# A change to a kernel

A Trainium2 kernel in raw Bass. Each change is traced through the code before it is run; then its result is given, and at the end why.

## The inputs

From the reference program:

~~~python
D_MODEL = 2048
BATCH = 1
SEQ = 256
DEPTH = 1
DIFF_HEADS = 8
DIFF_D = 64
NSA_HEADS = 8
NSA_KV = 2
NSA_GROUP = NSA_HEADS // NSA_KV
NSA_DK = 128
NSA_DV = 128
CMP_LEN = 32
CMP_STRIDE = 16
CMP_HIDDEN = 256
SLC_LEN = 64
SLC_TOPK = 16
WINDOW = 512
N_BUCKETS = 32
MAX_DISTANCE = 128
D_FF = 5632
CONV_W = 3
Q_BLOCK = 128
EPS = 1e-6
NEG = -1e30
FORCE = 1e30
TINY = 1e-30
DIFF_QK = DIFF_HEADS * 2 * DIFF_D
DIFF_V = DIFF_HEADS * 2 * DIFF_D
NSA_Q = NSA_HEADS * NSA_DK
NSA_K = NSA_KV * NSA_DK
NSA_V = NSA_KV * NSA_DV
N_GATES = NSA_HEADS * 3
SPLIT_SIZES = (DIFF_QK, DIFF_QK, DIFF_V, NSA_Q, NSA_K, NSA_V, NSA_K, NSA_V, NSA_K, NSA_V, N_GATES)
IN_COLS = 2 * DIFF_QK + DIFF_V + NSA_Q + 3 * (NSA_K + NSA_V) + N_GATES
MIX_WIDTH = DIFF_HEADS * 2 * DIFF_D + NSA_HEADS * NSA_DV
ATTN_WIDTH = D_MODEL // 2
HEAD_DIM = 64
N_Q_HEADS = ATTN_WIDTH // HEAD_DIM
N_KV_HEADS = 2
GROUP = N_Q_HEADS // N_KV_HEADS
KV_WIDTH = N_KV_HEADS * HEAD_DIM
WINDOW_2 = 128
BLOCK = 128
def setup_inputs(seed=0):
    out = dict(first_inputs(seed))
    for name, value in second_inputs(seed + 1).items():
        if name != "x":
            out[name + "_2"] = value
    return out
def setup_inputs(seed=0):
    import zlib
    import numpy as np
    out = dict(_drawn_inputs(seed))
    spreads = {}
    factors = {'lambda_q2': 8.0,
     'cmp_pos_k': 8.0,
     'conv_b': 5.884,
     'rnn_lb_logits_2': 8.0,
     'rnn_norm_gain_2': 3.908}
    for name, (base, spread) in spreads.items():
        noise = np.random.default_rng([zlib.crc32(name.encode()), seed]).standard_normal(out[name].shape)
        drawn = base * np.exp(spread * noise) if base else spread * noise
        out[name] = __import__('jax').numpy.asarray(drawn.astype(out[name].dtype))
    for name, factor in factors.items():
        out[name] = (out[name] * factor).astype(out[name].dtype)
    return out
~~~

## The kernel

This version passes the check below. Parts that the changes do not touch are left out, as marked.

~~~python
import math
import numpy as np
import concourse.bass as bass
from concourse import mybir
from contextlib import ExitStack
F32 = mybir.dt.float32
F32R = mybir.dt.float32r
I32 = mybir.dt.int32
ALU = mybir.AluOpType
ACT = mybir.ActivationFunctionType
AX = mybir.AxisListType
P = 128
D = 2048
S = 256
TT = S // P
KC = D // P
# ... lines 17 to 23 left out
NB_BUCKETS = 32
CMP_LEN, CMP_STRIDE, HID = 32, 16, 256
NC = (S - CMP_LEN) // CMP_STRIDE + 1
LAM_INIT = 0.8 - 0.6 * math.exp(0.0)
# ... lines 28 to 35 left out
SK = 384
# ... lines 37 to 41 left out
AHEAD = 3
# ... lines 43 to 121 left out
def buckets(d):
    half = NB_BUCKETS // 2
# ... lines 124 to 158 left out
def build(nc, w, out, scratch, roots):
# ... lines 160 to 162 left out
    def ev(name):
        if name not in sems:
            sems[name] = ctx.enter_context(nc.semaphore(name))
        return sems[name]
    with ctx:
# ... lines 168 to 173 left out
        ident = sb("ident", [P, P])
        grow = sb("grow", [P, D])
        cols = sb("cols", [P, 96])
# ... lines 177 to 181 left out
        half = sb("half", [P, 1])
# ... lines 183 to 186 left out
        actT = sb("actT", [P, KC, 2 * S], F32R, here)
        here.close()
        mixer1 = ExitStack()
        sb("actT_place1", [P, KC, 2 * S], F32R, mixer1)
# ... lines 191 to 194 left out
        DV = sb("DV", [P, TT, 1024], F32, mixer1)
# ... lines 196 to 199 left out
        work = sb("work", [P, 7 * SK], F32, mixer1)
# ... lines 201 to 207 left out
        ones = sb("ones", [P, P], F32, mixer1)
        gates = sb("gates", [P, TT, GATES], F32, mixer1)
        mixer1.close()
        scores = work[:, 0:2 * SK].rearrange("p (m k) -> p m k", m=2)
        probs = work[:, 2 * SK:3 * SK]
        probsT = work[:, 3 * SK:7 * SK].rearrange("p (a k) -> p a k", a=4)
        vecs = DV[:, 0, 0:6 * P].rearrange("p (r j) -> p r j", r=6)
        lamv = work[:, 0:256].rearrange("p (a c) -> p a c", a=4)
        tab = work[0:NB_BUCKETS, 512:528]
        hot = work[0:NB_BUCKETS, 1024:1024 + SK]
        urow = work[0:16, 2048:2048 + SK]
# ... lines 219 to 227 left out
        sb("actT_place2", [P, KC, 2 * S], F32R, mixer2)
# ... lines 229 to 241 left out
        far = win[:, 4096:4096 + SK]
        scores2 = win[:, 4480:4480 + 2 * SK].rearrange("p (a k) -> p a k", a=2)
        probsT2 = win[:, 5248:5248 + 2 * SK].rearrange("p (a k) -> p a k", a=2)
# ... lines 245 to 259 left out
        sb("actT_place", [P, KC, 2 * S], F32R, ffn)
# ... lines 261 to 269 left out
        PS = ctx.enter_context(nc.psum_tensor("PS", [P, 8, 512], F32))
# ... lines 271 to 275 left out
        GAIN = {"n1": 0, "n2": 16, "n3": 32, "n4": 48, "attn": 64, "subln": 72, "rnn": 73, "one": 74}
        C_LB = 76
        def gain_of(turn, c):
            if turn == "mix1":
                at = GAIN["subln"] if c < HD else GAIN["one"]
            elif turn == "mix2":
                at = GAIN["attn"] + c if c < 8 else GAIN["rnn"]
            else:
                at = GAIN[turn] + c
            return cols[:, at:at + 1]
        def src_of(turn, t, c):
            if turn == "mix1":
                return DV[:, t, c * P:(c + 1) * P]
            if turn == "mix2":
# ... lines 290 to 301 left out
        def tok_order(eng, name, tile, take, before, defer, extra, ahead, beside=None):
            g, pairs = G[name], PAIRS[name]
            T = g.tiles
            def one(i, b, base, prev):
                for j in range(T):
                    if not (b == 0 and j < AHEAD and prev is None and before is None):
# ... lines 308 to 313 left out
                    if prev is None and beside is not None and AHEAD <= j < AHEAD + 5:
                        beside(j - AHEAD)
# ... lines 316 to 343 left out
        def region1_width(n):
            if n >= IN1_TILES:
                return TILE
            kind, _, wd = IN1_BLOCKS[in1_block(n)[0]]
# ... lines 348 to 381 left out
        def _(sp):
            def tile_in(slot, n, src, dst):
                sp.wait_ge(ev("lo_done"), n + 1)
                sp.dma_start(dst, src).then_inc(ev(f"landed{slot}"), 16)
            def tok_block(name, i, b, base):
                m, k0 = WT[name]
                col, _, _, wd = place(name, i, b)
# ... lines 389 to 393 left out
            def tok(name):
                g = G[name]
                if PAIRS[name]:
                    with sp.Fori(0, PAIRS[name]) as i:
                        for b in range(2):
                            tok_block(name, i, b, i * (2 * g.tiles) + (g.first + b * g.tiles))
                for b in range(2 * PAIRS[name], g.blocks):
                    tok_block(name, None, b, g.first + b * g.tiles)
            def feat(name):
                m, c0, other, step = UP[name]
                with sp.Fori(0, G[name].blocks) as i:
                    for j in range(FT):
                        q, kh = j // (FT // 2), j % (FT // 2)
                        src = m[kh * FC * P:(kh + 1) * FC * P, bass.ds(i * step + (c0 + q * other), FW)]
# ... lines 408 to 416 stand in the diff
                    k, j = in1_block(n)
                    kind, col, wd = IN1_BLOCKS[k]
                    chunks = TC if kind == "tok" else FC
                    src = w["w_in"][0][chunks * j * P:chunks * (j + 1) * P, col:col + wd]
                else:
                    b, q = out1_tile(n)
                    chunks, wd, row = TC, NW, (TC * q + 8) % KC
                    src = w["w_out"][0][row * P:(row + TC) * P, b * NW:(b + 1) * NW]
# ... lines 425 to 439 left out
            tok("down2a")
            feat("up2b")
            tok("down2b")
            for k in range(PIECES):
                sp.wait_ge(ev("resid"), 3 * PIECES + k + 1)
                t, at = (0, slice(1024 * k, 1024 * k + 1024)) if k < 2 else (1, slice(512 * (k - 2), 512 * (k - 1)))
                sp.dma_start(out[0, t * P:(t + 1) * P, at], x[:, t, at]).then_inc(ev("stored"), 16)
# ... lines 447 to 454 stand in the diff
            for j in range(3):
                pool.dma_start(vecs[0:88, 2 + j, :], w["conv_w"][0, j].rearrange("(r f) -> r f", f=P)).then_inc(ev("more_vecs_in"), 16)
            pool.dma_start(vecs[0:88, 5, :], w["conv_b"][0].rearrange("(r f) -> r f", f=P)).then_inc(ev("more_vecs_in"), 16)
# ... lines 458 to 465 stand in the diff
            pool.wait_ge(ev("constants_set"), 1)
            def inv_sqrt(n, dst, src, k):
                pool.wait_ge(ev("var"), n)
                pool.tensor_tensor(dst, src, half[:, 0:1].broadcast_to((P, k)), ALU.pow).then_inc(ev("rstd"), 1)
            def root_rows(n, k):
                pool.wait_ge(ev("rstd"), n)
                for t in range(TT):
                    pool.dma_start(roots[t].rearrange("(p o) -> p o", o=1), small[:, 4 + t:5 + t]).then_inc(ev("roots_out"), 16)
                pool.wait_ge(ev("roots_out"), 16 * TT * k)
                if k > 1:
                    pool.wait_ge(ev("pre_scaled"), G["up2a"].acc)
# ... lines 477 to 480 left out
            pool.wait_ge(ev("urow"), 2)
            pool.dma_start(scratch, urow.rearrange("h (o k) -> h o k", o=1).broadcast_to((16, 16, SK))).then_inc(ev("scratch_out"), 16)
# ... lines 483 to 490 left out
            pool.wait_ge(ev("actlo_n1"), KC)
# ... lines 492 to 494 left out
            for at in range(0, P, 16):
                pool.dma_start(bias[at:at + 16, :, :], bass.AP(scratch.tensor, P - 1 - at, [[SK - 1, 16], [16 * SK, 16], [1, S]]))\
                    .then_inc(ev("bias_in"), 16)
            pool.wait_ge(ev("cols"), 1)
# ... lines 499 to 507 left out
            for j, nm in enumerate(("cmp_k_w2", "cmp_v_w2")):
                pool.dma_start(w2[:, j, :, :], w[nm][0].rearrange("(a p) n -> p a n", p=P)).then_inc(ev("w2_in"), 16)
# ... lines 510 to 549 left out
        def _(act):
            def first_tile(name, j):
# ... lines 552 to 555 left out
                nc.scalar.activation(whi[:, j % SPLITS, 0:wd], stage[:, j, 0:wd], ACT.Copy).then_inc(ev("hi_done"), 1)
# ... lines 557 to 568 left out
            def passage(name, nxt, turn, nth):
# ... lines 570 to 576 left out
                split_turned(turn, range(0, 8), TURN_BANK[turn])
                if nxt == "in2":
                    first_tile(nxt, 4)
                split_turned(turn, range(8, KC), TURN_BANK[turn])
                squares_of_x(nth, (1,))
            def tok(name, dst, before=None, defer=False, beside=None):
                g = G[name]
                junk = PS[:, 4 * (1 - g.turned):4 * (1 - g.turned) + 4, :]
                def tile(i, b, j, n):
# ... lines 586 to 589 left out
                    nc.scalar.activation(whi[:, s % SPLITS, 0:wd], stage[:, s % STAGES, 0:wd], ACT.Copy)\
                        .then_inc(ev("hi_done"), 1)
                def take(i, b):
# ... lines 593 to 604 left out
                    for t in range(TT):
                        last = nc.scalar.activation(dst[:, t, span(col, wd)], PS[:, 4 * g.turned + 2 * bank + t, 0:wd], ACT.Copy)
# ... lines 607 to 626 left out
            def split_turned(turn, chunks=range(KC), banks=range(8)):
                for c in chunks:
                    act.wait_ge(ev("turned_" + turn), c // 2 + 1)
                    nc.scalar.activation(actT[:, c, 0:S], PS[:, banks[c // 2], (c % 2) * S:(c % 2 + 1) * S], ACT.Copy,
                                         scale=gain_of(turn, c)).then_inc(ev("acthi_" + turn), 1)
            def feat(name, conv, before=None, beside=None):
                g = G[name]
                gT = gT1 if conv else gT2
                def tiles(i, js):
                    for j in js:
                        act.wait_ge(ev("tile_used"), used(i * FT + (g.first + j - SPLITS + 1)))
                        act.wait_ge(ev(f"landed{j}"), i * 16 + (g.first // STAGES + 1) * 16)
                        nc.scalar.activation(whi[:, j % SPLITS, :], stage[:, j, :], ACT.Copy).then_inc(ev("hi_done"), 1)
                        if beside is not None and isinstance(i, int) and i == 0:
                            beside(j - 4)
                def low_sums(i, s):
                    act.wait_ge(ev("tile_used"), used(i * FT + (g.first + FT)))
                    nc.scalar.activation(lowsum, PS[:, 4 * (s ^ g.turned):4 * (s ^ g.turned) + 4, S:2 * S], ACT.Copy).then_inc(ev("low_out"), 1)
# ... lines 645 to 657 left out
                def high_parts(i):
# ... lines 659 to 661 left out
                    nc.scalar.activation(gT[:, span(i * k, k), 0:S], post[:, 0:k, :], ACT.Copy).then_inc(ev("g_hi"), 1)
# ... lines 663 to 684 left out
                    if part == 0:
                        low_sums(g.blocks - 1, 1)
                    if part == 1 and conv:
                        first_tap(g.blocks - 1)
                    if part == 2:
                        gelu(g.blocks - 1)
                        high_parts(g.blocks - 1)
# ... lines 692 to 706 stand in the diff
                nc.scalar.activation(in1_dst(k), PS[:, b:b + 2, S:2 * S], ACT.Copy, scale=in1_root(k)).then_inc(ev("in1_low"), 1)
            def in1_tokens(k):
                act.wait_ge(ev("tile_used"), used(IN1_FIRST[k] + 8))
                act.wait_ge(ev("rstd"), 1)
                for t in range(TT):
                    nc.scalar.activation(in1_tok_dst(k)[:, t, :], PS[:, 2 * (k % 2) + t, 0:IN1_BLOCKS[k][2]], ACT.Copy,
                                         scale=small[:, 4 + t:5 + t])\
                        .then_inc(ev("in1_tok"), 1)
            def branch_exp(r):
                act.wait_ge(ev("branch_max"), r + 1)
                for q, (lo, hi) in enumerate(((0, P), (P, SK))):
# ... lines 718 to 720 left out
            def branch_turned(r):
# ... lines 722 to 724 left out
                nc.scalar.activation(probsT[:, r % 2, :], PS[:, 5, 0:SK], ACT.Copy).then_inc(ev("branch_pt_out"), 1)
            def branches_out(h):
                act.wait_ge(ev("branch_pv_mm"), 2 * h + 2)
                nc.scalar.activation(branch_out[:, h, :], PS[:, 6, 0:S], ACT.Copy).then_inc(ev("branch_o"), 1)
            def diff_exp(r):
                act.wait_ge(ev("diff_max"), r + 1)
                for m in range(2):
                    for q, (lo, hi) in enumerate(((0, P), (P, SK))):
# ... lines 733 to 736 left out
            def diff_turned(r):
# ... lines 738 to 742 left out
                nc.scalar.activation(probsT[:, r % 4, :], PS[:, 6, 0:SK], ACT.Copy).then_inc(ev("diff_pt_out"), 1)
# ... lines 744 to 751 left out
            def compressed_part(v):
                act.wait_ge(ev("cmp_used"), 8 * (v + 1))
                act.wait_ge(ev("blocks_done"), 9)
                nc.scalar.activation(part[:, v, :], PS[:, 7, 0:HID], ACT.Copy).then_inc(ev("part_out"), 1)
# ... lines 756 to 763 left out
            def compressed_turned(k):
                act.wait_ge(ev("pc_mm"), k + 1)
                nc.scalar.activation(pcT[:, k, :], PS[:, 7, S:2 * S], ACT.Copy).then_inc(ev("pc_out"), 1)
            def branch_high(i):
                act.wait_ge(ev("tile_used"), used(IN1_FIRST[-1] + i + 1))
                for h in (2 * i, 2 * i + 1):
                    act.wait_ge(ev("branch_sum"), h + 1)
                    nc.scalar.activation(actT[:, h, 0:S], branch_out[:, h, :], ACT.Copy).then_inc(ev("acthi_mix1"), 1)
            def diff_high(p):
                act.wait_ge(ev("tile_used"), used(IN1_FIRST[-1] + 4 + p + 1))
                act.wait_ge(ev("turned_mix1"), p + 1)
                for c in (2 * p, 2 * p + 1):
                    nc.scalar.activation(actT[:, HN + c, 0:S], PS[:, DIFF_BANK[p], c % 2 * S:(c % 2 + 1) * S], ACT.Copy,
# ... lines 777 to 785 left out
            for n in range(AHEAD, REGION1_TILES):
# ... lines 787 to 789 left out
                nc.scalar.activation(whi[:, n % SPLITS, 0:wd], stage[:, n % STAGES, 0:wd], ACT.Copy).then_inc(ev("hi_done"), 1)
# ... lines 791 to 838 left out
            def low_sums2(k):
                b = IN2_BANKS[k][0]
                act.wait_ge(ev("tile_used"), used(G["in2"].first + IN2_FIRST[k] + 4))
                nc.scalar.activation(feat_dst(k), PS[:, b:b + 2, S:2 * S], ACT.Copy,
                                     scale=64 ** -0.5 if FEAT_NO[k] < 4 else 1.0).then_inc(ev("in2_low"), 1)
            def tokens_out(k):
                act.wait_ge(ev("rstd"), 9)
                for t in range(TT):
# ... lines 847 to 850 left out
                    nc.scalar.activation(tok_dst(k)[:, t, :], PS[:, IN2_BANKS[k][t], 0:IN2_BLOCKS[k][2]], ACT.Copy,
# ... lines 852 to 867 left out
            def window_exp(s):
                act.wait_ge(ev("max2"), s + 1)
                for q, (lo, hi) in enumerate(((0, P), (P, SK))):
# ... lines 871 to 874 left out
            def window_turned(s):
# ... lines 876 to 878 left out
                nc.scalar.activation(probsT2[:, s % 2, :], PS[:, 5 + 2 * (s % 2), 0:SK], ACT.Copy).then_inc(ev("pt_out2"), 1)
# ... lines 880 to 884 left out
            def blocks_out():
                act.wait_ge(ev("level_out"), 5)
                for q in range(P // NARROW):
                    at = slice(q * NARROW, (q + 1) * NARROW)
                    last = nc.scalar.activation(attT[at, :, at], attC[at, :, :], ACT.Copy)
                last.then_inc(ev("att_out"), 1)
            def quarters_out():
                act.wait_ge(ev("level_mm"), 6)
                for half in range(2):
                    at = half * WIDE
                    last = nc.scalar.activation(attT[at:at + NARROW, :, at + NARROW:at + WIDE],
                                                PS[at:at + NARROW, 6, :].rearrange("p (r t) -> p r t", t=NARROW), ACT.Copy)
                last.then_inc(ev("att_out"), 1)
            def halves_out():
                act.wait_ge(ev("level_mm"), 7)
                for t in range(TT):
                    last = nc.scalar.activation(attT[:, :, :].rearrange("p (h t) c -> p t h c", t=TT)[0:WIDE, t, :, WIDE:P],
                                                PS[t * WIDE:(t + 1) * WIDE, 7, :].rearrange("p (h c) -> p h c", c=WIDE), ACT.Copy)
                last.then_inc(ev("att_out"), 1)
            def cross_out():
                act.wait_ge(ev("level_mm"), 8)
                nc.scalar.activation(crossT, PS[:, 5:7, :].rearrange("p a (h t) -> p (a h) t", t=P), ACT.Copy).then_inc(ev("cross_out"), 1)
            def o_out(g):
                act.wait_ge(ev("o_mm"), g + 1)
                src = PS[:, 6 - 2 * g:8 - 2 * g, :].rearrange("p a (r j) -> p (a r) j", j=P)
                nc.scalar.activation(o_rows[:, 8 * g:8 * g + 8, :], src, ACT.Copy)
# ... lines 911 to 913 left out
            for n in range(FIRST["in2"], IN2_TILES + AHEAD):
# ... lines 915 to 917 left out
                nc.scalar.activation(whi[:, n % SPLITS, 0:wd], stage[:, n % STAGES, 0:wd], ACT.Copy).then_inc(ev("hi_done"), 1)
# ... lines 919 to 941 left out
                if n in (89, 90):
                    split_turned("mix2", range(6 * (n - 89), 6 * (n - 88)), MIX2_BANK)
# ... lines 944 to 949 left out
            def last_chunks(j):
                if j == 2:
                    split_turned("mix2", range(12, KC), MIX2_BANK)
# ... lines 953 to 961 left out
        def _(dve):
# ... lines 963 to 1065 left out
            def mean_square(k, src, dst, count, ready, n):
                dve.wait_ge(ev(ready), n)
                nc.vector.tensor_scalar(dst, src, 1.0 / count, EPS, ALU.mult, ALU.add).then_inc(ev("var"), 1)
            def root_of_x(k, n):
                dve.wait_ge(ev("ssq"), k)
                me(nc.vector.tensor_reduce(small[:, 0:2], parts[:, :, 4:6], AX.X, ALU.add))
                nc.vector.tensor_scalar(small[:, 2:4], small[:, 0:2], 1.0 / D, EPS, ALU.mult, ALU.add).then_inc(ev("var"), 1)
# ... lines 1073 to 1077 left out
            def split_turned(turn, chunks=range(KC), banks=range(8)):
                for c in chunks:
                    dve.wait_ge(ev("acthi_" + turn), c // 2 * 2 + 2)
                    nc.vector.scalar_tensor_tensor(actT[:, c, S:2 * S], PS[:, banks[c // 2], (c % 2) * S:(c % 2 + 1) * S],
                                                   gain_of(turn, c), actT[:, c, 0:S].bitcast(F32),
                                                   ALU.mult, ALU.subtract).then_inc(ev("actlo_" + turn), 1)
            def first_parts(name):
                dve.wait_ge(ev("part"), 5 * NORMED[name] + 3)
                me(nc.vector.tensor_reduce(small[:, 22:24], parts[:, :, 0:3], AX.X, ALU.add))
                me(nc.vector.tensor_scalar(small[:, 22:24], small[:, 22:24], 1.0 / D, EPS, ALU.mult, ALU.add))
            def last_part(name, add, t, nxt=None):
# ... lines 1089 to 1102 left out
                if add:
                    me(weighed)
# ... lines 1105 to 1113 left out
            def passage(name, add, nxt, turn):
# ... lines 1115 to 1125 left out
                split_turned(turn, range(0, 8), TURN_BANK[turn])
                residual(name, 1, LAST)
                if nxt == "in2":
                    first_tile(nxt, 3)
                    split_turned(turn, range(8, 12), TURN_BANK[turn])
                    first_tile(nxt, 4)
                else:
                    first_tile(nxt, 2)
                    split_turned(turn, range(8, 12), TURN_BANK[turn])
                    first_tile(nxt, 3)
                split_turned(turn, range(12, KC), TURN_BANK[turn])
            def me(ins):
                then(dve, "dve", ins)
            def nothing():
                pass
            dve.sem_inc(ev("lo_done"), STAGES)
# ... lines 1142 to 1162 stand in the diff
            def lambdas():
                dve.wait_ge(ev("lam_in"), 64)
                dve.wait_ge(ev("cols"), 1)
                me(nc.vector.tensor_tensor(lamv[:, 0:2, :], lamv[:, 0:2, :], lamv[:, 2:4, :], ALU.mult))
                me(nc.vector.tensor_tensor(lbs[:, 32:40], cols[:, C_LB:C_LB + 8], cols[:, C_LB + 8:C_LB + 16], ALU.max))
                nc.vector.tensor_tensor(lbs[:, 0:8], cols[:, C_LB:C_LB + 8], lbs[:, 32:40], ALU.subtract)
                nc.vector.tensor_tensor(lbs[:, 8:16], cols[:, C_LB + 8:C_LB + 16], lbs[:, 32:40], ALU.subtract)
                nc.vector.tensor_reduce(small[:, 8:10], lamv[:, 0:2, :], AX.X, ALU.add).then_inc(ev("lam_dot"), 1)
            def lambdas_done():
                dve.wait_ge(ev("early_exp"), 1)
                me(nc.vector.tensor_tensor(small[:, 12:13], small[:, 11:12], small[:, 10:11], ALU.subtract))
                me(nc.vector.tensor_scalar(small[:, 12:13], small[:, 12:13], LAM_INIT, None, ALU.subtract))
                me(nc.vector.tensor_tensor(lbs[:, 32:40], lbs[:, 16:24], lbs[:, 24:32], ALU.add))
                me(nc.vector.reciprocal(lbs[:, 32:40], lbs[:, 32:40]))
                me(nc.vector.tensor_tensor(lbs[:, 32:40], lbs[:, 16:24], lbs[:, 32:40], ALU.mult))
                me(nc.vector.tensor_scalar(lbs[:, 40:48], lbs[:, 32:40], -1.0, 1.0, ALU.mult, ALU.add))
            def root_diagonal():
                dve.wait_ge(ev("rstd"), 1)
                dve.wait_ge(ev("ident_in"), 16)
                for t in range(TT):
                    nc.vector.tensor_scalar(rootd[:, t, :], ident[:, :], small[:, 4 + t:5 + t], None, ALU.mult).then_inc(ev("diag"), 1)
# ... lines 1184 to 1201 left out
            def with_bias(to, src, head):
                nc.vector.scalar_tensor_tensor(to[:, 0:P], src[:, 0:P], small[:, 4:5], bias[:, head, P:S], ALU.mult, ALU.add)
                return nc.vector.scalar_tensor_tensor(to[:, P:SK], src[:, P:SK], small[:, 5:6], bias[:, head, :], ALU.mult, ALU.add)
            def branch_front(r):
# ... lines 1206 to 1210 left out
                me(with_bias(scores[:, r % 2, :], PS[:, 4, :], HD + r // 2))
                nc.vector.tensor_reduce(stat[:, r % 2, 0:1], scores[:, r % 2, 0:P], AX.X, ALU.max, negate=True)
                nc.vector.tensor_reduce(stat[:, r % 2, 1:2], scores[:, r % 2, P:SK], AX.X, ALU.max, negate=True)\
                    .then_inc(ev("branch_max"), 1)
            def branch_weigh(r):
# ... lines 1216 to 1219 left out
                me(nc.vector.reciprocal(st[:, 8:10], st[:, 4:6]))
                me(nc.vector.tensor_tensor(wt, st[:, 8:10], gate[:, :, r // 2, 1 + r % 2], ALU.mult))
                nc.vector.tensor_scalar(scores[:, r % 2, 0:P], scores[:, r % 2, 0:P], wt[:, 0:1], None, ALU.mult)
                nc.vector.tensor_scalar(scores[:, r % 2, P:SK], scores[:, r % 2, P:SK], wt[:, 1:2], None, ALU.mult)\
                    .then_inc(ev("branch_probs"), 1)
            def diff_front(r):
# ... lines 1226 to 1230 left out
                nm = stat[:, r % 2, 0:4].rearrange("p (m q) -> p m q", q=2)
                for m in range(2):
                    last = with_bias(scores[:, m, :], PS[:, 4 + m, :], r)
                me(last)
                nc.vector.tensor_reduce(nm[:, :, 0], scores[:, :, 0:P], AX.X, ALU.max, negate=True)
                nc.vector.tensor_reduce(nm[:, :, 1], scores[:, :, P:SK], AX.X, ALU.max, negate=True).then_inc(ev("diff_max"), 1)
            def diff_weigh(r):
                dve.wait_ge(ev("diff_exp"), r + 1)
                st = stat[:, r % 2, :]
                me(nc.vector.reciprocal(st[:, 8:12], st[:, 4:8]))
                me(nc.vector.tensor_scalar(st[:, 10:12], st[:, 10:12], small[:, 12:13], None, ALU.mult))
                if r >= 1:
                    dve.wait_ge(ev("diff_pt_mm"), r)
                for q, (lo, hi) in enumerate(((0, P), (P, SK))):
                    last = nc.vector.tensor_scalar(probs[:, lo:hi], scores[:, 0, lo:hi], st[:, 8 + q:9 + q], None, ALU.mult)
                me(last)
                for q, (lo, hi) in enumerate(((0, P), (P, SK))):
# ... lines 1248 to 1270 left out
            def masked(src, k, op):
# ... lines 1272 to 1274 left out
                me(last)
# ... lines 1276 to 1282 left out
            def compressed_scores():
                dve.wait_ge(ev("keep_in"), 48)
                dve.wait_ge(ev("constants_set"), 3)
# ... lines 1286 to 1293 left out
                me(last)
                masked(pcs, 1, ALU.add)
                me(nc.vector.tensor_reduce(flat_c[:, 0, :], flat_p, AX.X, ALU.max))
                nc.vector.tensor_tensor(flat_p, flat_p, wide(0), ALU.subtract).then_inc(ev("cmp_shift"), 1)
            def compressed_probs():
                dve.wait_ge(ev("cmp_exp"), 1)
                masked(pcs, 0, ALU.mult)
                me(nc.vector.tensor_reduce(flat_c[:, 1, :], flat_p, AX.X, ALU.add))
                me(nc.vector.tensor_scalar(flat_c[:, 1, :], flat_c[:, 1, :], TINY, None, ALU.max))
                me(nc.vector.reciprocal(flat_c[:, 1, :], flat_c[:, 1, :]))
                me(nc.vector.tensor_tensor(cst[:, 2, :, :], cst[:, 1, :, :], gate[:, :, :, 0], ALU.mult))
# ... lines 1305 to 1321 left out
            for n in range(AHEAD, REGION1_TILES):
# ... lines 1323 to 1380 left out
            me(nc.vector.memset(pre[:, :, 0:2], 0.0))
# ... lines 1382 to 1421 left out
            def span_products(g):
                for e in range(6):
                    two = spans_of(e, 4 * g, 4).rearrange("p (b two) -> p b two", two=2)
                    me(nc.vector.tensor_tensor(spans_of(e + 1, 4 * g, 4), two[:, :, 0], two[:, :, 1], ALU.mult))
            def front2(s):
# ... lines 1427 to 1430 left out
                me(nc.vector.scalar_tensor_tensor(scores2[:, s % 2, :], far, slope, PS[:, 4 + 2 * (s % 2), 0:SK], ALU.mult, ALU.add))
                st = stat[:, s % 2, :]
                nc.vector.tensor_reduce(st[:, 0:1], scores2[:, s % 2, 0:P], AX.X, ALU.max, negate=True)
                me(nc.vector.tensor_reduce(st[:, 1:2], scores2[:, s % 2, P:SK], AX.X, ALU.max, negate=True))
                nc.vector.tensor_scalar(st[:, 0:2], st[:, 0:2], sinks[:, 1, s:s + 1], None, ALU.min).then_inc(ev("max2"), 1)
            def weigh2(s):
                dve.wait_ge(ev("exp2"), s + 1)
                st = stat[:, s % 2, :]
                me(nc.vector.tensor_tensor(st[:, 4:6], st[:, 4:6], st[:, 6:8], ALU.add))
                me(nc.vector.reciprocal(wsum[:, s % 4, :], st[:, 4:6]))
            def take_out2(s):
                dve.wait_ge(ev("pv_mm2"), s + 1)
                for t in range(TT):
                    last = nc.vector.tensor_scalar(wout[:, t, s * 64:(s + 1) * 64],
                                                   PS[:, 5 + 2 * (s % 2), SK + t * 64:SK + (t + 1) * 64], wsum[:, s % 4, t:t + 1], None, ALU.mult)
# ... lines 1446 to 1480 left out
                nc.vector.tensor_scalar(small[:, 18:20], small[:, 16:18], 1.0 / 1024, EPS, ALU.mult, ALU.add).then_inc(ev("var"), 1)
# ... lines 1482 to 1497 left out
            for n in range(FIRST["in2"], IN2_TILES + AHEAD):
# ... lines 1499 to 1506 left out
                if n == 22:
                    key_turned()
                    dve.wait_ge(ev("mix2_in"), 48)
                    me(nc.vector.tensor_scalar(sinks[:, 1, :], sinks[:, 0, :], -1.0, None, ALU.mult))
# ... lines 1511 to 1542 left out
                if n in (89, 90):
                    split_turned("mix2", range(6 * (n - 89), 6 * (n - 88)), MIX2_BANK)
# ... lines 1545 to 1548 left out
            def last_chunks(j):
                if j == 2:
                    split_turned("mix2", range(12, KC), MIX2_BANK)
# ... lines 1552 to 1565 left out
        def _(pe):
# ... lines 1567 to 1584 left out
            def turn_chunks(turn, cs, t=0):
                for c in cs:
                    o = PS[:, TURN_BANK[turn][c // 2], c % 2 * S:c % 2 * S + S]
                    at = slice(c * P, (c + 1) * P)
                    last = nc.tensor.transpose(o[:, t * P:(t + 1) * P], x[:, t, at], ident[:, :])
                    if t == 1 and c % 2:
                        last.then_inc(ev("turned_" + turn), 1)
            def passage(name, turn):
                n = NORMED[name]
                pe.wait_ge(ev("resid"), PIECES * n + 2)
                turn_chunks(turn, range(0, 10))
                pe.wait_ge(ev("resid"), PIECES * n + 3)
                turn_chunks(turn, range(0, 4), t=1)
                turn_chunks(turn, range(10, 12))
                pe.wait_ge(ev("resid"), PIECES * n + 4)
                turn_chunks(turn, range(4, 8), t=1)
                pe.wait_ge(ev("resid"), PIECES * n + 5)
                turn_chunks(turn, range(8, 12), t=1)
            def last_chunks(turn):
                n = {"n2": 0, "n3": 1, "n4": 2}[turn]
                pe.wait_ge(ev("actlo_" + turn), 4)
                turn_chunks(turn, range(12, KC))
                pe.wait_ge(ev("resid"), PIECES * n + 6)
                turn_chunks(turn, range(12, KC), t=1)
            def tok(name, lhs, up=None, turned=None, extra=None, between=None):
                g, pairs = G[name], PAIRS[name]
                T = g.tiles
                def one(i, b, base):
                    _, nb, bank, wd = place(name, i, b)
# ... lines 1614 to 1645 left out
            def feat(name, down=None, turned=None):
                g = G[name]
                def one(i, s):
# ... lines 1649 to 1652 left out
                    for j in range(FT):
# ... lines 1654 to 1656 left out
                        for c in range(FC):
# ... lines 1658 to 1664 left out
                            for f in range(2):
                                o = PS[:, 4 * (s ^ g.turned) + 2 * (j // (FT // 2)) + f, :]
                                at = slice(c * FW + f * P, c * FW + (f + 1) * P)
                                last = nc.tensor.matmul(o[:, S:2 * S], wlo[:, j % SPLITS, at], actT[:, k, 0:S],
                                                        start=False, stop=k == KC - 1)
                        last.then_inc(ev("tile_used"), 1)
                if turned is not None:
                    one(0, 0)
                    one(1, 1)
# ... lines 1674 to 1700 stand in the diff
                for j in range(4):
                    last = nc.tensor.transpose(PS[:, 6, j * P:j * P + 88], vecs[0:88, 2 + j, :], ident[0:88, 0:88])
                last.then_inc(ev("more_vecs_mm"), 1)
            def root_row_made():
                pe.wait_ge(ev("diag"), TT)
                pe.wait_ge(ev("constants_set"), 2)
                for t in range(TT):
                    last = nc.tensor.matmul(PS[:, 4, t * P:(t + 1) * P], ones[:, :], rootd[:, t, :], start=True, stop=True)
                last.then_inc(ev("row_mm"), 1)
            def in1_tile(n):
# ... lines 1711 to 1716 stand in the diff
                    if k - 2 in IN1_FEAT:
                        pe.wait_ge(ev("in1_join"), IN1_FEAT[k - 2] + 1)
                    else:
                        pe.wait_ge(ev("in1_tok"), 2 * IN1_TOK[k - 2] + 2)
                pe.wait_ge(ev("lo_done"), n + 1 + STAGES)
                if kind == "feat":
                    for c in range(FC):
# ... lines 1724 to 1727 left out
                        for f in range(2):
                            o, at = PS[:, bank + f, :], slice(c * FW + f * P, c * FW + (f + 1) * P)
                            last = nc.tensor.matmul(o[:, S:2 * S], wlo[:, s, at], actT[:, at_k, 0:S], start=False, stop=at_k == KC - 1)
# ... lines 1731 to 1733 left out
            def tok_tile(bank, s, wd, first):
                for c in range(TC):
                    at_k = first + c
                    h, l = whi[:, s, c * wd:(c + 1) * wd], wlo[:, s, c * wd:(c + 1) * wd]
                    for t in range(TT):
# ... lines 1739 to 1742 left out
                        last = nc.tensor.matmul(o, al, h, start=False, stop=at_k == KC - 1)
                return last
            def out1_here(n):
                b, q = out1_tile(n)
                if q == 0:
# ... lines 1748 to 1751 left out
                    if b == 3:
                        pe.wait_ge(ev("actlo_mix1"), KC)
# ... lines 1754 to 1796 left out
            def logits_turn():
                pe.wait_ge(ev("logits_out"), 1)
                for t in range(TT):
                    for g in range(NKV):
                        last = nc.tensor.transpose(PS[:, 7, t * S + g * P:t * S + (g + 1) * P], logitsT[:, g, t, :], ident[:, :])
                last.then_inc(ev("logits_mm"), 1)
            def compressed_turn(k):
# ... lines 1804 to 1806 left out
                for t in range(TT):
                    last = nc.tensor.transpose(PS[:, 7, S + t * P:S + (t + 1) * P],
                                               pcs[:, t, 4 * k:4 * k + 4, :].rearrange("p h c -> p (h c)"), ident[:, :])
# ... lines 1810 to 1817 left out
            def branch_scores(r):
# ... lines 1819 to 1825 left out
                nc.tensor.matmul(o[:, P:SK], q[:, P:S], k[:, 0:S], start=True, stop=True).then_inc(ev("branch_log_mm"), 1)
            def branch_turn(r):
# ... lines 1828 to 1830 left out
                for b in range(3):
                    last = nc.tensor.transpose(PS[:, 5, b * P:(b + 1) * P], scores[:, r % 2, b * P:(b + 1) * P], ident[:, :])
                last.then_inc(ev("branch_pt_mm"), 1)
            def branch_values(r):
# ... lines 1835 to 1843 left out
                nc.tensor.matmul(PS[:, 6, P:S], v[1], pt[:, S:SK], start=False, stop=kind == 1)\
# ... lines 1845 to 1858 left out
            def diff_turn(r):
# ... lines 1860 to 1864 left out
                for b in range(3):
                    last = nc.tensor.transpose(PS[:, 6, b * P:(b + 1) * P], probs[:, b * P:(b + 1) * P], ident[:, :])
# ... lines 1867 to 1882 left out
            def diff_chunks(k):
# ... lines 1884 to 1889 left out
                for c in range(4 * k, 4 * k + 4):
                    for t in range(TT):
                        at = c % 2 * S + t * P
                        last = nc.tensor.transpose(PS[:, DIFF_BANK[c // 2], at:at + P], src_of("mix1", t, c), ident[:, :])
# ... lines 1894 to 1939 left out
            def in2_tile(n):
                k, j = in2_block(n)
                kind, _, wd = IN2_BLOCKS[k]
# ... lines 1943 to 1957 left out
                if kind == "feat":
                    for c in range(FC):
# ... lines 1960 to 1963 left out
                        for f in range(2):
                            o, at = PS[:, banks[f], :], slice(c * FW + f * P, c * FW + (f + 1) * P)
                            last = nc.tensor.matmul(o[:, S:2 * S], wlo[:, s, at], actT[:, at_k, 0:S], start=False, stop=at_k == KC - 1)
                else:
                    for t in range(TT):
                        if t == 1 and j == 0 and k >= 14:
                            pe.wait_ge(ev("in2_tok"), 2 * TOK_NO[k - 1] + 1)
                        for c in range(TC):
# ... lines 1972 to 1977 left out
                            last = nc.tensor.matmul(o, al, h, start=False, stop=at_k == KC - 1)
# ... lines 1979 to 1981 left out
            def key_turn():
                pe.wait_ge(ev("kdup"), 1)
                pe.wait_ge(ev("actlo_n3"), KC)
# ... lines 1985 to 2141 left out
~~~

## The check

Each version is built for the chip and then run in the instruction-level simulator with its race detector on. The run must end, and the outputs must be finite and agree with the reference within bounds. A version can fail by a data race, a semaphore race, a deadlock, NaN or inf, wrong values, a read of memory that it has not written, or a refusal by the build. The simulator fills memory that was never written with NaN and refuses most reads of bytes that still belong to an earlier tile.

## Change 1, to the kernel above

~~~diff
--- before.py
+++ after.py
@@ -408,9 +408,9 @@
                         tile_in(j, i * FT + (G[name].first + j), src.rearrange("(c p) n -> p c n", p=P),
                                 stage[:, j, :].rearrange("p (c n) -> p c n", c=FC))
             sp.dma_start(ident[:, :], w["ident"]).then_inc(ev("ident_in"), 16)
-            for r0, nm, k in ((0, "pre_mix_norm", 16), (16, "pre_ffn_norm", 16), (32, "mix_pre_gain_2", 16),
-                              (48, "mlp_pre_gain_2", 16), (64, "attn_out_gain_2", 8), (72, "diff_subln", 1),
-                              (73, "rnn_norm_gain_2", 1)):
+            sp.dma_start(vecs[0:16, 0, :], w["pre_mix_norm"][0].rearrange("(r f) -> r f", f=P)).then_inc(ev("first_gain_in"), 16)
+            for r0, nm, k in ((16, "pre_ffn_norm", 16), (32, "mix_pre_gain_2", 16), (48, "mlp_pre_gain_2", 16),
+                              (64, "attn_out_gain_2", 8), (72, "diff_subln", 1), (73, "rnn_norm_gain_2", 1)):
                 sp.dma_start(vecs[r0:r0 + k, 0, :], w[nm][0].rearrange("(r f) -> r f", f=P)).then_inc(ev("vecs_in"), 16)
             for n in range(REGION1_TILES):
                 if n < IN1_TILES:
@@ -447,8 +447,11 @@
             sp.wait_ge(ev("stored"), 16 * PIECES)
         @block.gpsimd
         def _(pool):
+            pool.memset(ones[:, :], 1.0).then_inc(ev("constants_set"), 1)
+            pool.memset(half[:, :], -0.5).then_inc(ev("constants_set"), 1)
             pool.dma_start(tab, w["rel_bias"]).then_inc(ev("tab_in"), 16)
             pool.dma_start(hot, w["onehot"]).then_inc(ev("tab_in"), 16)
+            pool.wait_ge(ev("x1_in"), 16)
             pool.dma_start(vecs[74:90, 0, :], w["rnn_lb_logits_2"].rearrange("l (r f) -> (l r) f", f=P)).then_inc(ev("more_vecs_in"), 16)
             pool.dma_start(vecs[0:CMP_LEN, 1, :], w["cmp_pos_k"][0]).then_inc(ev("more_vecs_in"), 16)
             pool.dma_start(vecs[CMP_LEN:2 * CMP_LEN, 1, :], w["cmp_pos_v"][0]).then_inc(ev("more_vecs_in"), 16)
@@ -458,8 +461,6 @@
             pool.dma_start(stack[:, :], w["stack"]).then_inc(ev("keep_in"), 16)
             for j, nm in enumerate(("lambda_q1", "lambda_q2", "lambda_k1", "lambda_k2")):
                 pool.dma_start(lamv[:, j, :], w[nm][0:1, :].broadcast_to((P, 64))).then_inc(ev("lam_in"), 16)
-            pool.memset(half[:, :], -0.5).then_inc(ev("constants_set"), 1)
-            pool.memset(ones[:, :], 1.0).then_inc(ev("constants_set"), 1)
             pool.memset(pcs[:, :, :, :], 0.0).then_inc(ev("constants_set"), 1)
             pool.dma_start(keepc[:, 0, :, :], w["cmp_keep"]).then_inc(ev("keep_in"), 16)
             pool.dma_start(keepc[:, 1, :, :], w["cmp_drop"]).then_inc(ev("keep_in"), 16)
@@ -692,15 +693,17 @@
                 return tail
             act.sem_inc(ev("begun"), 1)
             for t in range(TT):
-                act.dma_start(x[:, t, :], w["x"][0, t * P:(t + 1) * P, :]).then_inc(ev("x_in"), 16)
+                act.dma_start(x[:, t, :], w["x"][0, t * P:(t + 1) * P, :]).then_inc(ev(f"x{t}_in"), 16)
+            act.wait_ge(ev("vecs_mm"), 1)
+            nc.scalar.activation(cols[:, 0:16], PS[:, 7, 0:16], ACT.Copy).then_inc(ev("gains"), 1)
             act.wait_ge(ev("gains"), 1)
-            split_turned("n1", range(8))
             for j in range(AHEAD):
+                split_turned("n1", range(4 * j, 4 * j + 4))
                 act.wait_ge(ev(f"landed{j}"), 16)
                 nc.scalar.activation(whi[:, j, :], stage[:, j, :], ACT.Copy).then_inc(ev("hi_done"), 1)
-                if j < 2:
-                    split_turned("n1", range(8 + 4 * j, 12 + 4 * j))
-            act.wait_ge(ev("x_in"), 32)
+            split_turned("n1", range(4 * AHEAD, KC))
+            act.wait_ge(ev("x0_in"), 16)
+            act.wait_ge(ev("x1_in"), 16)
             def in1_low_sums(k):
                 b = 2 * (k % 2)
                 act.wait_ge(ev("tile_used"), used(IN1_FIRST[k] + 4))
@@ -1142,21 +1145,21 @@
             dve.sem_inc(ev("acc_free"), 2)
             dve.sem_inc(ev("pre_done"), 2)
             dve.sem_inc(ev("g_lo"), 1)
-            dve.wait_ge(ev("urow_mm"), 1)
+            nc.vector.memset(cols[:, 74:75], 1.0)
             nc.vector.memset(urow[:, S:SK], NEG).then_inc(ev("urow"), 1)
-            nc.vector.tensor_copy(urow[:, 0:S], PS[0:16, 5, 0:S]).then_inc(ev("urow"), 1)
-            dve.wait_ge(ev("vecs_mm"), 1)
-            me(nc.vector.tensor_copy(cols[:, 0:74], PS[:, 7, 0:74]))
-            me(nc.vector.tensor_scalar(cols[:, 72:73], cols[:, 72:73], 1.0 - LAM_INIT, None, ALU.mult))
-            nc.vector.memset(cols[:, 74:75], 1.0).then_inc(ev("gains"), 1)
-            split_turned("n1", range(8))
+            dve.wait_ge(ev("gains"), 1)
             for j in range(AHEAD):
+                split_turned("n1", range(4 * j, 4 * j + 4))
+                if j == 0:
+                    dve.wait_ge(ev("urow_mm"), 1)
+                    nc.vector.tensor_copy(urow[:, 0:S], PS[0:16, 1, 0:S]).then_inc(ev("urow"), 1)
                 dve.wait_ge(ev("hi_done"), j + 1)
                 nc.vector.tensor_tensor(wlo[:, j, :], stage[:, j, :], whi[:, j, :].bitcast(F32), ALU.subtract).then_inc(ev("lo_done"), 1)
-                if j < 2:
-                    split_turned("n1", range(8 + 4 * j, 12 + 4 * j))
+            split_turned("n1", range(4 * AHEAD, KC))
             def other_vectors():
                 dve.wait_ge(ev("more_vecs_mm"), 1)
+                me(nc.vector.tensor_copy(cols[:, 16:74], PS[:, 7, 16:74]))
+                me(nc.vector.tensor_scalar(cols[:, 72:73], cols[:, 72:73], 1.0 - LAM_INIT, None, ALU.mult))
                 me(nc.vector.tensor_copy(cols[:, C_LB:C_LB + 16], PS[:, 7, 74:90]))
                 nc.vector.tensor_copy(convT[:, :, :], PS[:, 6, :].rearrange("p (j f) -> p j f", j=4)[:, :, 0:88])
                 nc.vector.tensor_copy(posT[:, :, :], PS[:, 7, 128:192].rearrange("p (v l) -> p v l", v=2)).then_inc(ev("cols"), 1)
@@ -1674,27 +1677,37 @@
                 with pe.Fori(1 if turned is not None else 0, g.blocks // 2) as r:
                     for s in range(2):
                         one(r * 2 + s, s)
-            def turn(name, ready, n):
-                for c in range(KC):
-                    if name == "n1" and c == 10:
-                        pe.wait_ge(ev("urow"), 2)
-                    if name == "n1" and c == 14:
-                        pe.wait_ge(ev("gains"), 1)
-                    for t in range(TT):
+            def keep_busy(out, count):
+                for _ in range(count):
+                    nc.tensor.matmul(out, ones[:, :], ones[:, :], start=True, stop=True)
+            def turn(name):
+                for t in range(TT):
+                    if t == 1:
+                        keep_busy(PS[:, 7, S + P:2 * S], 6)
+                    pe.wait_ge(ev(f"x{t}_in"), 16)
+                    for c in range(KC):
+                        if t == 0 and c == 14:
+                            pe.wait_ge(ev("gains"), 1)
                         at = (c % 2) * S + t * P
                         last = nc.tensor.transpose(PS[:, c // 2, at:at + P], src_of(name, t, c), ident[:, :])
-                    if c % 2:
-                        last.then_inc(ev("turned_" + name), 1)
+                        if t == 1 and c % 2:
+                            last.then_inc(ev("turned_" + name), 1)
             pe.sem_inc(ev("tile_used"), SPLITS)
+            pe.wait_ge(ev("constants_set"), 1)
+            keep_busy(PS[:, 6, 0:P], 28)
+            pe.wait_ge(ev("ident_in"), 16)
+            pe.wait_ge(ev("first_gain_in"), 16)
+            nc.tensor.transpose(PS[:, 7, 0:16], vecs[0:16, 0, :], ident[0:16, 0:16]).then_inc(ev("vecs_mm"), 1)
+            turn("n1")
+            pe.wait_ge(ev("actlo_n1"), 2)
+            keep_busy(PS[:, 0, 0:P], 6)
             pe.wait_ge(ev("tab_in"), 32)
-            nc.tensor.matmul(PS[0:16, 5, 0:SK], tab, hot, start=True, stop=True).then_inc(ev("urow_mm"), 1)
-            pe.wait_ge(ev("ident_in"), 16)
-            pe.wait_ge(ev("vecs_in"), 16 * 7)
-            nc.tensor.transpose(PS[:, 7, 0:74], vecs[0:74, 0, :], ident[0:74, 0:74]).then_inc(ev("vecs_mm"), 1)
-            pe.wait_ge(ev("x_in"), 32)
-            turn("n1", "x_in", 32)
+            pe.wait_ge(ev("actlo_n1"), 4)
+            nc.tensor.matmul(PS[0:16, 1, 0:SK], tab, hot, start=True, stop=True).then_inc(ev("urow_mm"), 1)
+            keep_busy(PS[:, 0, 0:P], 5)
             def other_vectors():
                 pe.wait_ge(ev("actlo_n1"), KC)
+                pe.wait_ge(ev("vecs_in"), 16 * 6)
                 pe.wait_ge(ev("more_vecs_in"), 16 * 7)
                 nc.tensor.transpose(PS[:, 7, 0:90], vecs[0:90, 0, :], ident[0:90, 0:90])
                 nc.tensor.transpose(PS[:, 7, 128:192], vecs[0:64, 1, :], ident[0:64, 0:64])
@@ -1711,6 +1724,8 @@
                 k, j = in1_block(n)
                 kind, _, wd = IN1_BLOCKS[k]
                 bank, s = 2 * (k % 2), n % SPLITS
+                if n == 0:
+                    pe.wait_ge(ev("urow"), 2)
                 if k == 0:
                     pe.wait_ge(ev("actlo_n1"), FC * (j + 1))
                 elif j == 0 and k >= 2:
~~~

### Trace

1. Hunks in order.
 - SP: the n1 gain rows go to `vecs[0:16, 0, :]` under a new semaphore `first_gain_in`. The six other loads keep `vecs_in`.
 - Pool: memsets of `ones`, then `half`, move to the front. A wait on `x1_in` comes after the two `tab_in` DMAs. The old `half`, `ones` pair is removed.
 - ACT: `x_in` becomes `x0_in` and `x1_in`. ACT copies PSUM bank 7 columns 0:16 to `cols[:, 0:16]` and increments `gains`. The n1 splits are interleaved in fours.
 - DVE: the memset of `cols[:, 74:75]` and the NEG memset of `urow` move earlier. The urow copy reads bank 1. The copy of columns 16:74 moves into `other_vectors`.
 - PE: `keep_busy` matmuls write banks 6, 7 and 0. `turn` becomes t-outer. The urow matmul moves to bank 1 after n1.
 - `in1_tile(0)` waits `urow` >= 2.

2. Gain path. Is `cols[:, 0:16]` written before use? SP loads 16 rows; PE waits `first_gain_in` >= 16 and `ident_in` >= 16, transposes to bank 7 and increments `vecs_mm`. ACT waits `vecs_mm` 1, copies, increments `gains`, and waits `gains` 1 itself before using a column as scale. DVE also waits `gains` 1. `gain_of("n1", c)` reads columns 0 to 15 only, so the range is covered.

3. Counts. `vecs_in` has six loads, and PE's `other_vectors` waits 16 * 6 = 96. `more_vecs_in` has 1 + 2 + 3 + 1 = 7 loads against 16 * 7. PE has already waited `first_gain_in`, so rows 0:90 are written before the second transpose. Columns 16:74 then reach `cols` ahead of the increment of `cols`.

4. Bank 7 while ACT copies the gains. Can PE write it meanwhile? At t = 0, chunks 0 to 13 go to banks 0 to 6. At c = 14 PE waits `gains` 1, after ACT's read. `keep_busy(PS[:, 7, S + P:2 * S], 6)` writes columns 384:512 later, and chunk 15 at t = 1 overwrites them on the same in-order PE. `turned_n1` is incremented only at t = 1, odd c, so no reader of a chunk starts before both halves are present.

5. Banks 0 and 1 after the turn. PE waits `actlo_n1` >= 2 before `keep_busy(PS[:, 0, 0:P], 6)`. DVE increments that after reading chunks 0 and 1, and it waited for ACT's reads through `acthi_n1`. For bank 1, PE waits `actlo_n1` >= 4. The urow matmul writes bank 1, DVE waits `urow_mm` and copies, and the next `keep_busy` touches bank 0 only. `in1_tile(0)` has k = 0 and banks 0, 1; its `urow` >= 2 wait puts DVE's read first.

6. Deadlock around j = 0? DVE runs splits 0 to 3 and then waits `urow_mm`. PE needs `actlo_n1` 2 and 4, both given by those splits, and `tab_in` 32, whose DMAs Pool issues ahead of its `x1_in` wait. ACT issues both x loads first. ACT's split 0 to 3 needs `turned_n1` 2, from PE's turn, which needs `gains`, already given. j = 1 covers chunks 4 to 7, j = 2 covers 8 to 11, and the tail 12 to 15. No cycle appears. Other users of `x_in`, if any, are in left-out lines.

7. `urow` lies in `work` columns 2048:2432. `tab` ends at 528, `hot` at 1408 and `lamv` at 256. The earlier memset overlaps none of them.

8. Reordered memsets. Each waiter on `constants_set` needs checking. Formerly 1 meant `half`, 2 meant `ones`, 3 meant `pcs`. Now 1 means `ones`, 2 means `half`. PE waits 1 before reading `ones`, which is right; `root_row_made` waits 2, which includes `ones`; DVE waits 3 for `pcs`. Pool itself keeps `pool.wait_ge(ev("constants_set"), 1)` and then runs `pool.tensor_tensor(dst, src, half[:, 0:1].broadcast_to((P, k)), ALU.pow)`. That wait is now met by `ones` alone, so it no longer covers `half`.

9. Does anything else order the `half` memset before that read? `inv_sqrt` also waits `var`, raised by DVE. The DVE chain runs through ACT and PE, and PE's early wait is `constants_set` >= 1 only. The wait for 2 in `root_row_made` follows `diag`, which follows `rstd` 1, so it comes after the first pow. `x1_in` comes from an ACT-issued DMA and says nothing about Pool's writes. The `tab_in` DMAs are issued by Pool after the memset, but issue is not completion of an earlier engine write.

10. Does Pool program order close it? The Trainium skill's GPSIMD page says completion gates what waits on the instruction's semaphore and does not hold back the next Pool instruction. The stale case it measures is a read across cores. Here every core reads its own 16 partitions, so real staleness is unlikely, with many instructions between. The page does not state that a same-core write has drained, though. Elsewhere the code puts a semaphore wait on same-engine dependences: `me(...)` on DVE, and ACT's new wait on its own `gains`. The Pool wait was that guard, and its count is now stale.

11. The rest: the unguarded memset of `cols[:, 74:75]` is followed by DVE semaphores in order before any mix1 reader. New matmul operands are fp32 SBUF with fp32 PSUM outputs of 128 columns, within one bank.

12. Weighing. The PSUM and handshake moves close. The one open access is Pool's read of `half` behind a wait that `ones` satisfies, on every schedule. A happens-before detector should report it as an unordered write and read in SBUF; values would probably still be right. The doubt is whether the detector accepts same-core Pool order. The forecast is a data race.

Verdict before the run: it fails with a data race (chance of passing: 36 in 100).

### Result

The version failed with a data race.

~~~text
RaceCondition: Single-core race (core 0)
READ(half) without proper synchronization with prior op WRITE(half) which is Pool instruction #6, but this READ is only synchronized with Pool instructions through #5.
Prior Instruction I-1754 :  PL Memset out=[dt.float32@half_set:[[1, 128], [1, 1]]] mode=Const constant=3204448256  update:S[constants_set]++1
Current Instruction I-1777 :  PL TensorTensor wait:S[var]>=1 out=[dt.float32@small_set+4:[[24, 128], [1, 2]]] in=[dt.float32@small_set+2:[[24, 128], [1, 2]], dt.float32@half_set:[[1, 128], [0, 2]]] op=AluOpType.pow  update:S[rstd]++1
~~~

## Trying a fix

Steps 8 and 9 found it: WRITE(`half`) is Pool instruction #6 (I-1754), while I-1777's pow is ordered only through #5, the `ones` memset. Pool's wait must count both memsets; restoring the old order would instead break PE's wait of 1 for `ones`.

~~~diff
--- before.py
+++ after.py
@@ -465,5 +465,5 @@
             pool.dma_start(keepc[:, 0, :, :], w["cmp_keep"]).then_inc(ev("keep_in"), 16)
             pool.dma_start(keepc[:, 1, :, :], w["cmp_drop"]).then_inc(ev("keep_in"), 16)
-            pool.wait_ge(ev("constants_set"), 1)
+            pool.wait_ge(ev("constants_set"), 2)
             def inv_sqrt(n, dst, src, k):
                 pool.wait_ge(ev("var"), n)
~~~

A count of 2 includes the `half` memset, so every later pow on Pool is ordered after it. Both memsets stand at the head of Pool's program and wait for nothing, so the wait cannot deadlock. PE's waits of 1 and 2 and DVE's 3 still match. The remaining risk is a second fault that the first one hid, perhaps in the moved bank 0, 1 or 7 accesses; the printed handshakes there close, so a pass is likely. Chance of passing: 85 in 100.

The patched version passed the check.

The pass confirms that a count of 2 orders the write of `half` before the pow. It does not show wrong values without the wait, and the patched version was not run on a chip. The patch cures the fault and gives up nothing: both memset increments head Pool's queue. Swapping the two memsets would serve as well, if PE's early wait before `keep_busy` rose to 2. The pass covers the hunks only together.

## Why change 1 failed

Of the instructions that increment a shared semaphore, a wait covers only those that its count needs; the check's message asks for synchronization even between these two Pool instructions. Before the change `half` came first, so a count of 1 covered it. The GPSIMD page of the Trainium skill gives the hazard for partitions another core wrote; here each core reads what it wrote itself, so harm on a chip is unclear.

The trace in hindsight. The forecast of a data race was right. Steps 8 and 9 decided it, and they hold. The result settles the doubt of steps 10 and 12: the detector does not accept Pool program order for this write and read. Step 6 left other users of `x_in` to left-out lines; the pass of the patched version shows no deadlock from them. Step 10's "real staleness is unlikely" is a guess that no run tests.

To carry over. When instructions that increment one shared semaphore are reordered, recheck every wait on it by which producer each count now stands for, including a wait on the producing engine's own queue.
